# A change to a kernel

A Trainium2 kernel in Tile. Each change is traced through the code before it is run; then its result is given, and at the end why.

## The inputs

From the reference program:

~~~python
D_MODEL = 1024
BATCH = 1
SEQ = 256
DEPTH = 2
GRID_W = 64
CTX_LEN = 256
HEAD_DIM = 64
N_FREQ = HEAD_DIM // 4
ROPE_BASE = 10000.0
Q_BLOCK = 128
BRANCH_WIDTH = D_MODEL // 2
N_BRANCHES = 3
A_Q_HEADS = BRANCH_WIDTH // HEAD_DIM
A_KV_HEADS = 2
A_GROUP = A_Q_HEADS // A_KV_HEADS
B_DV = 128
B_HEADS = BRANCH_WIDTH // B_DV
B_DK = 64
GLA_RANK = 16
GLA_TAU = 16.0
GLA_CHUNK = 64
C_HEADS = BRANCH_WIDTH // (2 * HEAD_DIM)
FFN_DIM = 2816
CONV_WIDTH = 3
ADA_CHUNKS = 6
EPS = 1e-6
PROJ_SIZES = (
    A_Q_HEADS * HEAD_DIM, A_KV_HEADS * HEAD_DIM, A_KV_HEADS * HEAD_DIM,
    B_HEADS * B_DK, B_HEADS * B_DK, B_HEADS * B_DV, B_HEADS * B_DV,
    2 * GLA_RANK,
    C_HEADS * 2 * HEAD_DIM, C_HEADS * 2 * HEAD_DIM, C_HEADS * 2 * HEAD_DIM,
    N_BRANCHES * D_MODEL,
)
PROJ_TOTAL = sum(PROJ_SIZES)
SPLIT_POINTS = tuple(int(v) for v in np.cumsum(PROJ_SIZES)[:-1])
kernel_name = 'hybrid_gated_parallel_mixer_dit_block'
_drawn_inputs = setup_inputs
def setup_inputs(seed: int = 0) -> dict:
    key = jax.random.key(seed)
    ks = jax.random.split(key, 20)
    nrm = jax.random.normal
    f = jnp.float32
    return {
        'x': nrm(ks[0], (BATCH, SEQ, D_MODEL), f),
        'c': nrm(ks[1], (BATCH, D_MODEL), f),
        'ctx': nrm(ks[2], (BATCH, CTX_LEN, D_MODEL), f),
        'c_ctx': nrm(ks[3], (D_MODEL,), f),
        'ada_w': nrm(ks[4], (DEPTH, D_MODEL, ADA_CHUNKS * D_MODEL), f) * (0.5 * D_MODEL ** -0.5),
        'ada_b': 0.02 * nrm(ks[5], (DEPTH, ADA_CHUNKS * D_MODEL), f),
        'norm_g': 1.0 + 0.05 * nrm(ks[6], (DEPTH, 4, D_MODEL), f),
        'w_in': nrm(ks[7], (DEPTH, D_MODEL, PROJ_TOTAL), f) * D_MODEL ** -0.5,
        'qk_norm_a': 1.0 + 0.05 * nrm(ks[8], (DEPTH, 2, HEAD_DIM), f),
        'gla_w_decay': nrm(ks[9], (DEPTH, 2, GLA_RANK, B_HEADS * B_DK), f) * GLA_RANK ** -0.5,
        'gla_b_decay': 0.1 * nrm(ks[10], (DEPTH, 2, B_HEADS * B_DK), f),
        'gla_norm': 1.0 + 0.05 * nrm(ks[11], (DEPTH, B_DV), f),
        'diff_lambda': 0.1 * nrm(ks[12], (DEPTH, 4, HEAD_DIM), f),
        'diff_norm': 1.0 + 0.05 * nrm(ks[13], (DEPTH, 2 * HEAD_DIM), f),
        'w_branch': nrm(ks[14], (DEPTH, N_BRANCHES, BRANCH_WIDTH, D_MODEL), f) * BRANCH_WIDTH ** -0.5,
        'w_out': nrm(ks[15], (DEPTH, D_MODEL, D_MODEL), f) * D_MODEL ** -0.5,
        'w_ffn_in': nrm(ks[16], (DEPTH, D_MODEL, 2 * FFN_DIM), f) * D_MODEL ** -0.5,
        'ffn_conv_w': nrm(ks[17], (DEPTH, CONV_WIDTH, FFN_DIM), f) * CONV_WIDTH ** -0.5,
        'ffn_conv_b': 0.02 * nrm(ks[18], (DEPTH, FFN_DIM), f),
        'w_ffn_out': nrm(ks[19], (DEPTH, FFN_DIM, D_MODEL), f) * FFN_DIM ** -0.5,
    }
def setup_inputs(seed=0):
    import zlib
    import numpy as np
    out = dict(_drawn_inputs(seed))
    spreads = {}
    factors = {'qk_norm_a': 8.0,
     'gla_b_decay': 4.379,
     'gla_norm': 3.958,
     'diff_lambda': 4.279,
     'diff_norm': 3.148,
     'ffn_conv_b': 7.532}
    for name, (base, spread) in spreads.items():
        noise = np.random.default_rng([zlib.crc32(name.encode()), seed]).standard_normal(out[name].shape)
        drawn = base * np.exp(spread * noise) if base else spread * noise
        out[name] = __import__('jax').numpy.asarray(drawn.astype(out[name].dtype))
    for name, factor in factors.items():
        out[name] = (out[name] * factor).astype(out[name].dtype)
    return out
~~~

## The kernel

This version passes the check below. Parts that the changes do not touch are left out, as marked.

~~~python
import math
from contextlib import ExitStack, nullcontext
from functools import partial
from itertools import chain, islice
import numpy as np
import concourse.bass as bass
import concourse.tile as tile
from concourse import mybir
F32 = mybir.dt.float32
F32R = mybir.dt.float32r
I32 = mybir.dt.int32
AF = mybir.ActivationFunctionType
ALU = mybir.AluOpType
AX = mybir.AxisListType
P = 128
D = 1024
KD = D // P
SEQ = 256
CTX = 256
T = SEQ + CTX
DEPTH = 2
HD = 64
GRID_W = 64
N_FREQ = 16
ROPE_BASE = 10000.0
FFN = 2816
NF = FFN // P
CH = 64
EPS = 1e-6
VW = (272, 272, 320, 320)
VFROM = (0, 272, 544, 864)
WCH = 1024
MM_BANKS = 3
VK = ((0, 3), (3, 6), (6, 8))
OFF = {"qa": 0, "ka": 512, "va": 640, "qb": 768, "kb": 1024, "vb": 1280, "gb": 1792,
       "rb": 2304, "qc": 2336, "kc": 2848, "vc": 3360, "gt": 3872}
SLICED = (("kb", 0), ("kb", 1), ("qb", 0), ("qb", 1), ("gb", 0), ("gb", 1))
V_VB, V_RB, V_VA, V_VC = 0, 512, 0, 128
C_ID, C_COS, C_SIN, C_HO, C_TRI, C_TRSF, C_TRSB, C_N = 0, 128, 384, 640, 672, 928, 1056, 1184
L_G, L_AB, L_CW, L_CB, L_GQ, L_GK, L_GLA, L_DIF, L_LAM, L_N = 0, 32, 80, 146, 168, 169, 170, 171, 172, 428
# ... lines 41 to 67 left out
def weight_offsets():
    off, at = {}, 0
    for key, n in weight_plan():
        off[key] = (at, n)
        at += P * n
    return off, at
def stationary(w):
    k, c = w.shape
    return w.reshape(k // P, P, c).transpose(1, 0, 2).reshape(P, -1)
# ... lines 77 to 105 left out
def shape_constants():
    c = np.zeros((P, C_N), np.float32)
    t = np.arange(P)
    same = (t[:, None] // CH) == (t[None, :] // CH)
    le = t[:, None] <= t[None, :]
    ge = t[:, None] >= t[None, :]
    c[:, C_ID:C_ID + P] = np.eye(P)
    c[:, C_TRI:C_TRI + P] = (same & le) / 16.0
# ... lines 114 to 128 left out
def pack_small(l, norm_g, ada_b, conv_w, conv_b, qk_g, gla_g, lam, diff_g):
    v = np.empty((P, L_N), np.float32)
    v[:, L_G:L_G + 32] = norm_g[l].reshape(4 * KD, P).T
    v[:, L_AB:L_AB + 48] = ada_b[l].reshape(48, P).T
    v[:, L_CW:L_CW + 66] = conv_w[l].reshape(3 * NF, P).T
    v[:, L_CB:L_CB + 22] = conv_b[l].reshape(NF, P).T
    v[:, L_GQ] = np.tile(qk_g[l, 0], 2)
    v[:, L_GK] = np.tile(qk_g[l, 1], 2)
    v[:, L_GLA] = gla_g[l]
    v[:, L_DIF] = diff_g[l]
    v[:, L_LAM:L_LAM + 256] = lam[l].reshape(1, 256)
    return v
def pack_decay(l, w, b):
    a = np.zeros((33, 4, 2, HD), np.float32)
    for s in range(2):
        a[16 * s:16 * s + 16, :, s, :] = w[l, s].reshape(16, 4, HD)
        a[32, :, s, :] = b[l, s].reshape(4, HD)
    a = a.reshape(33, 512)
    return np.concatenate([a[:32], a[:32], a, a[32:]])
class Net:
    def __init__(self, ctx, tc, x, ctxt, cc, consts, masks, small, decay, wflat, ada, adat, ada0, out):
# ... lines 150 to 153 left out
        pool = lambda name, **k: ctx.enter_context(tc.tile_pool(name=name, **k))
# ... lines 155 to 162 left out
        self.ccs = cp.tile([P, KD, 2], F32, name="ccs")
        nc.sync.dma_start(self.ccs, cc)
        self.ident = cp.tile([P, P], F32, name="ident")
        self.S = [cp.tile([P, L_LAM], F32, name=f"S{l}") for l in range(DEPTH)]
        self.C = cp.tile([P, C_TRI - C_COS], F32, name="C")
        self.mhalf = cp.tile([P, 16], F32, name="mhalf")
        nc.vector.memset(self.mhalf, -0.5)
        self.ones = cp.tile([P, 32], F32, name="ones")
        nc.vector.memset(self.ones, 1.0)
        self.MV = [cp.tile([P, 48, 2], F32, name=f"MV{l}") for l in range(DEPTH)]
        nc.gpsimd.memset(self.MV[1], 0.0)
        self.G = [{k: cp.tile([P, KD, 2], F32, name=f"{k}{l}") for k in ("A1", "G1", "A2", "G2")} for l in range(DEPTH)]
        self.lam = [cp.tile([P, 1], F32, name=f"lam{l}") for l in range(DEPTH)]
        self.gdif = [cp.tile([P, 1], F32, name=f"gdif{l}") for l in range(DEPTH)]
        self.ggla = [cp.tile([P, 1], F32, name=f"ggla{l}") for l in range(DEPTH)]
        self.scol = cp.tile([P, KD, 32], F32, name="scol")
        nc.vector.memset(self.scol, 0.0)
        e = self.sm.tile([P, KD, 2], F32, tag="cc", name="cce")
        nc.scalar.activation(e, self.ccs, AF.Exp, scale=-1.0)
        e2 = self.sm.tile([P, KD, 2], F32, tag="cc", name="cce2")
        nc.vector.tensor_scalar_add(e2, e, 1.0)
        e3 = self.sm.tile([P, KD, 2], F32, tag="cc", name="cce3")
        nc.vector.reciprocal(e3, e2)
        nc.vector.tensor_mul(self.scol[:, :, 0:2], self.ccs, e3)
        self.sdram = pool("dram", bufs=1, space=bass.MemoryType.DRAM).tile([2, D], F32, name="sdram")
    def silu_out(self):
        nc = self.nc
        tp = self.ps()[:KD, :2 * P]
        for g in range(2):
            nc.tensor.transpose(tp[:, g * P:(g + 1) * P], self.scol[:, :, g], self.ident)
        for g in range(2):
            s = self.sm.tile([P, P], F32, tag="arow", name=self.nm("sout"), bufs=2)[:KD]
            nc.vector.tensor_copy(s, tp[:, g * P:(g + 1) * P])
            nc.gpsimd.dma_start(self.sdram[g].rearrange("(k p) -> k p", p=P), s)
    def silu_rows(self, pool, streams):
        rows = pool.tile([P, len(streams), D], F32, tag="srow", name=self.nm("srow"), bufs=1)
        for i, g in enumerate(streams):
            self.nc.gpsimd.dma_start(rows[:, i], self.sdram[g].partition_broadcast(P))
        return rows
    def first_constants(self):
        self.nc.sync.dma_start(self.ident, self.d["consts"][:, C_ID:C_ID + P])
        self.nc.sync.dma_start(self.S[0], self.d["small"][0, :, :L_LAM])
    def later_constants(self):
        self.nc.sync.dma_start(self.S[1], self.d["small"][1, :, :L_LAM])
        self.nc.sync.dma_start(self.C, self.d["consts"][:, C_COS:C_TRI])
        for l in range(DEPTH):
            self.lambdas(l)
        self.silu_out()
    def nm(self, s):
        self.n += 1
        return f"{s}_{self.n}"
    def raw(self, n):
        return self.wp.tile([P, WCH], F32, tag="raw", name=self.nm("raw"), bufs=5)[:, :n]
    def ps(self):
        return self.psp.tile([P, 512], F32, tag="ps", name=self.nm("ps"))
    def mm(self):
        return self.mmp.tile([P, 512], F32, tag="mm", name=self.nm("mm"))
    def st(self, n=4):
        return self.sm.tile([P, 8], F32, tag="st", name=self.nm("st"), bufs=24)[:, :n]
    def lambdas(self, l):
# ... lines 223 to 226 left out
        pr = self.sm.tile([P, 2, HD], F32, tag="lamp", name=self.nm("lamp"), bufs=1)
# ... lines 228 to 236 left out
        nc.vector.tensor_scalar_mul(self.gdif[l], self.S[l][:, L_DIF:L_DIF + 1], 1.0 - init)
    def ada_unit(self, l, cols, raw=None):
        nc = self.nc
        bank = self.ps()
# ... lines 241 to 243 left out
        for k2 in range(0, KD, kb):
# ... lines 245 to 249 left out
            for k in range(kb):
                for j in range(nj):
                    nc.tensor.matmul(acc[32 * j:32 * j + 32, :], self.scol[:, k2 + k, :], r[:, k, j * P:(j + 1) * P],
                                     start=k2 + k == 0, stop=k2 + k == KD - 1, skip_group_check=True)
            yield 460
        self.ada_turn(l, cols, bank)
    def ada_turn(self, l, cols, bank):
        nc = self.nc
        nj = sum(n for _, n in cols) // P
        rows = self.sm.tile([P, P], F32, tag="arow", name=self.nm("arow"), bufs=2)
        nc.vector.tensor_copy(rows[:32 * nj], bank[:32 * nj, :P])
        tp = bank[:, P:P + 32 * nj]
        nc.tensor.transpose(tp, rows[:32 * nj], self.ident[:32 * nj, :32 * nj])
        self.ada_end(l, cols, tp.rearrange("p (j r) -> p j r", j=nj)[:, :, 0:2])
    def ada_end(self, l, cols, src):
        nc = self.nc
        j = 0
        for c0, n in cols:
            b, w = c0 // P, n // P
            nc.vector.tensor_tensor(self.MV[l][:, b:b + w, :], src[:, j:j + w], self.S[l][:, L_AB + b:L_AB + b + w].unsqueeze(2).to_broadcast([P, w, 2]), ALU.add)
            j += w
            kind, m0 = divmod(b, KD)
            self.ada_gains(l, kind, m0, m0 + w)
    def ada_gains(self, l, kind, m0, m1):
        nc = self.nc
        w = m1 - m0
        mv = self.MV[l][:, KD * kind + m0:KD * kind + m1, :]
        gain = lambda i: self.S[l][:, L_G + KD * i + m0:L_G + KD * i + m1].unsqueeze(2).to_broadcast([P, w, 2])
        if kind in (1, 4):
            nc.vector.scalar_tensor_tensor(self.G[l]["A1" if kind == 1 else "A2"][:, m0:m1, :], mv, 1.0, gain(kind // 2), ALU.add, ALU.mult)
        elif kind in (2, 5):
            nc.vector.tensor_tensor(self.G[l]["G1" if kind == 2 else "G2"][:, m0:m1, :], mv, gain(1 if kind == 2 else 3), ALU.mult)
    def ada_units(self, l, units):
        return chain(*(self.ada_unit(l, ((512 * i, 512),)) for i in units))
    def ada_dots(self, pool, blocks, streams):
        nc = self.nc
        rows = self.silu_rows(pool, streams)
        for l, b in blocks:
            r = self.raw(D)
            nc.sync.dma_start(r, self.d["adat"][l, b])
            for i, g in enumerate(streams):
                junk = pool.tile([P, D], mybir.dt.bfloat16, tag="junk", name=self.nm("adot"), bufs=1)
                nc.vector.tensor_tensor_reduce(junk, r, rows[:, i], 1.0, self.S[l][:, L_AB + b:L_AB + b + 1], ALU.mult, ALU.add, self.MV[l][:, b, g:g + 1])
            if b % KD == KD - 1 and 1 in streams:
                self.ada_gains(l, b // KD, 0, KD)
            yield 1500
    def weights(self, key, urgent=True):
        nc = self.nc
        at, n = self.woff[key]
        raw = self.raw(n)
        nc.sync.dma_start(raw, self.d["wflat"][at:at + P * n].rearrange("(p f) -> p f", p=P))
        with self.tc.high_priority() if urgent else nullcontext():
            h = self.wp.tile([P, WCH], F32R, tag="wh", name=self.nm("wh"))[:, :n]
            nc.scalar.copy(h, raw)
            lo = self.wp.tile([P, WCH], F32R, tag="wl", name=self.nm("wl"))[:, :n]
            nc.vector.tensor_sub(lo, raw, h.bitcast(F32))
        return h, lo
    def split(self, h, lo, x):
        self.nc.scalar.copy(h, x)
        self.nc.vector.tensor_sub(lo, x, h.bitcast(F32))
    def proj(self, ps, w, xh, xl, nk, first=True, last=True):
        wh, wl = w
        for k in range(nk):
            a, b = wh[:, k * P:(k + 1) * P], wl[:, k * P:(k + 1) * P]
            self.nc.tensor.matmul(ps, a, xh(k), start=first and k == 0, stop=False)
            self.nc.tensor.matmul(ps, a, xl(k), start=False, stop=False)
            self.nc.tensor.matmul(ps, b, xh(k), start=False, stop=last and k == nk - 1)
    def proj_steps(self, ps, w, xh, xl, nk):
        n = ps.shape[1]
        for k in range(nk):
            self.proj(ps, [a[:, k * P:(k + 1) * P] for a in w], lambda i: xh(k), lambda i: xl(k), 1, k == 0, k == nk - 1)
            yield 1.25 * n
    def rstd(self, ms, n):
        r = self.st(n)
        self.nc.gpsimd.tensor_tensor(r, ms, self.mhalf[:, :n], ALU.pow)
        return r
    def square_sums(self, junk, x, out):
        self.nc.scalar.activation(junk, x, AF.Square, scale=D ** -0.5, accum_out=out)
    def rms(self, junk, x):
        s, ms = self.st(1), self.st(1)
        self.square_sums(junk, x, s)
        self.nc.gpsimd.tensor_scalar_add(ms, s, EPS)
        return self.rstd(ms, 1)
    def scaled(self, dst, r, src):
        self.nc.scalar.activation(dst[:, :D // 2], src[:, :D // 2], AF.Copy, scale=r)
        self.nc.vector.tensor_scalar_mul(dst[:, D // 2:], src[:, D // 2:], r)
    def prenorm(self, tp, l, ms, hn, k, boff, dst):
        nc = self.nc
        ps = self.ps().rearrange("p (i c) -> p i c", i=2)
        todo = [(m, g) for m in ms for g in hn]
        with self.tc.high_priority():
            for i, (m, g) in enumerate(todo):
                for t in range(2):
                    nc.tensor.transpose(ps[:, i, t * P:(t + 1) * P], hn[g][t][:, m * P:(m + 1) * P], self.ident)
        for i, (m, g) in enumerate(todo):
            a, b = self.G[l][k][:, m, g:g + 1], self.MV[l][:, boff + m, g:g + 1]
            c = slice(g * CTX, (g + 1) * CTX)
            nc.scalar.activation(dst[0][:, m, c], ps[:, i], AF.Identity, bias=b, scale=a)
            t = tp.tile([P, SEQ], F32, tag="nt", name=self.nm("nt"), bufs=2)
            nc.vector.tensor_scalar(t, ps[:, i], a, b, ALU.mult, ALU.add)
            (nc.gpsimd if i % 2 else nc.vector).tensor_sub(dst[1][:, m, c], t, dst[0][:, m, c].bitcast(F32))
    def norm_in(self, tp, l, g, hs, k, boff, dst):
        hn = [tp.tile([P, D], F32, tag="yg", name=self.nm("hn"), bufs=4) for _ in hs]
        for t in range(2):
            self.scaled(hn[t], self.rms(hn[t], hs[t]), hs[t])
        for m in range(0, KD, 2):
            self.prenorm(tp, l, (m, m + 1), {g: hn}, k, boff, dst)
    def gate_rows(self, fp, l, k, g):
        nc = self.nc
        out = fp.tile([P, D], F32, tag="grow", name=self.nm("grow"), bufs=2)
        for half in range(2):
            ps = self.ps()
            for j in range(4):
                nc.tensor.transpose(ps[:, j * P:(j + 1) * P], self.G[l][k][:, 4 * half + j, g:g + 1].to_broadcast([P, P]), self.ident)
            nc.scalar.copy(out[:, half * 512:(half + 1) * 512], ps)
        return out
    def post_half(self, tp, y, gain, i, s, yg):
        c = slice(512 * i, 512 * i + 512)
        self.square_sums(tp.tile([P, 512], F32, tag="junk", name=self.nm("junk"), bufs=1), y, s[:, i:i + 1])
        self.nc.vector.tensor_mul(yg[:, c], y, gain[:, c])
    def post_end(self, s, yg, h):
        ms = self.st(1)
        self.nc.gpsimd.tensor_scalar(ms, s[:, 0:1], s[:, 1:2], EPS, ALU.add, ALU.add)
        self.nc.vector.scalar_tensor_tensor(h, yg, self.rstd(ms, 1), h, ALU.mult, ALU.add)
    def outputs(self, key, nk, x, tp, gains, order, fill=iter(())):
        y, part = {}, {}
        def half(i, gs):
            for g in gs:
                y[g] = [(self.mm if 2 * i + t < MM_BANKS and g == order[0] and len(order) > 1 else self.ps)() for t in range(2)]
            last = nk - (4 if i and (gs[0] or nk == KD) else 0)
            for k in range(0, last, 2):
                w = self.weights((*key, i, k))
                if i == 0:
                    next(fill, None)
                for j in range(2):
                    for g in gs:
# ... lines 386 to 393 left out
            for g in gs:
                for t in range(2):
                    self.post_half(tp, y[g][t], gains[g], i, *part[g, t])
        for g in order:
            for t in range(2):
                part[g, t] = self.st(2), tp.tile([P, D], F32, tag="yg", name=self.nm("yg"), bufs=4)
        half(0, order)
        for g in order:
            half(1, (g,))
        return part
    def tokens_proj(self, ps, x, w, first, last):
        (xh, xl), (wh, wl) = x, w
        self.nc.tensor.matmul(ps, xh, wh, start=first, stop=False)
        self.nc.tensor.matmul(ps, xh, wl, start=False, stop=False)
        self.nc.tensor.matmul(ps, xl, wh, start=False, stop=last)
    def rope(self, wk, x):
        nc = self.nc
        sh = wk.tile([P, SEQ], F32, tag="sh", name=self.nm("sh"), bufs=2)
        nc.vector.stream_shuffle(sh, x, [(i + 16) % 32 for i in range(32)])
        t = wk.tile([P, SEQ], F32, tag="rt", name=self.nm("rt"), bufs=2)
        nc.vector.tensor_mul(t, sh, self.C[:, C_SIN - C_COS:C_SIN - C_COS + SEQ])
        nc.gpsimd.tensor_mul(x, x, self.C[:, :SEQ])
        nc.vector.tensor_add(x, x, t)
    def stacked(self, wk, x, tag, bufs):
        nc = self.nc
        y = wk.tile([P, 2, x.shape[1]], F32R, tag=tag, name=self.nm(tag), bufs=bufs)
        for e in range(2):
            own, other = slice(HD * e, HD * e + HD), slice(HD - HD * e, P - HD * e)
            nc.scalar.copy(y[own, e, :], x[own])
            nc.vector.tensor_sub(y[other, e, :], x[own], y[own, e, :].bitcast(F32))
        return y
    def doubled(self, wk, x, tag, bufs, low_twice):
        nc = self.nc
        h = wk.tile([P, 2, x.shape[1]], F32R, tag=f"{tag}h", name=self.nm(tag), bufs=bufs)
        lo = wk.tile([P, 2, x.shape[1]], F32R, tag=f"{tag}l", name=self.nm(tag), bufs=bufs)
        for e in range(2):
            own, other = slice(HD * e, HD * e + HD), slice(HD - HD * e, P - HD * e)
            for o in (own, other):
                nc.scalar.copy(h[o, e, :], x[own])
                if o is own or low_twice:
                    nc.vector.tensor_sub(lo[o, e, :], x[own], h[own, e, :].bitcast(F32))
                else:
                    nc.gpsimd.memset(lo[o, e, :].bitcast(F32), 0.0)
        return h, lo
    def scores(self, parts):
        s = self.ps()[:, :parts[0][1].shape[1]]
        for i, (q, k) in enumerate(parts):
            self.nc.tensor.matmul(s, q, k, start=i == 0, stop=i == len(parts) - 1)
        return s
    def transposed(self, wk, p, nkeys, eng):
        nc = self.nc
        tp = self.ps()
        for k in range(nkeys // P):
            nc.tensor.transpose(tp[:, k * P:(k + 1) * P], p[:, k * P:(k + 1) * P], self.ident)
        pt = wk.tile([P, 512], F32, tag="pt", name=self.nm("pt"), bufs=3)[:, :nkeys]
        if eng:
            nc.scalar.copy(pt, tp[:, :nkeys])
        else:
            nc.vector.tensor_copy(pt, tp[:, :nkeys])
        return pt
    def headnorm(self, wk, o, rs):
        nc = self.nc
        nq = o.shape[1]
        on = wk.tile([P, nq, P], F32, tag="on", name=self.nm("on"), bufs=1)
        nc.vector.tensor_tensor(on, o, rs.unsqueeze(2).to_broadcast([P, nq, P]), ALU.mult)
        sq = wk.tile([P, nq, P], F32, tag="osq", name=self.nm("osq"), bufs=1)
        nc.scalar.activation(sq, on, AF.Square)
        ss = self.st(nq)
        nc.vector.reduce_sum(ss, sq, axis=AX.X)
        ms = self.st(nq)
        nc.gpsimd.tensor_scalar(ms, ss, 1.0 / P, EPS, ALU.mult, ALU.add)
        r = self.rstd(ms, nq)
        nc.vector.tensor_tensor(on, on, r.unsqueeze(2).to_broadcast([P, nq, P]), ALU.mult)
        return on
    def headnorm_out(self, on, yh, yl, gain):
        nc = self.nc
        nq = on.shape[1]
        tp = self.ps()[:, :nq * P]
        for q in range(nq):
            nc.tensor.transpose(tp[:, q * P:(q + 1) * P], on[:, q, :], self.ident)
        nc.scalar.activation(yh, tp, AF.Copy, scale=gain)
        nc.vector.scalar_tensor_tensor(yl, tp, gain, yh.bitcast(F32), ALU.mult, ALU.subtract)
    def vproj(self, l, u, V, blocks, tiles=range(4)):
        nc = self.nc
        uh, ul = u
        for b in blocks:
            ws = [self.weights((l, "v", b, i)) for i in range(len(VK))]
            n = VW[b]
            for t in tiles:
                ps = self.mm()[:, :n]
                for k in range(KD):
                    h, lo = ws[k // 3]
                    c = slice((k % 3) * n, (k % 3 + 1) * n)
                    tt = slice(t * P, (t + 1) * P)
                    nc.tensor.matmul(ps, uh[:, k, tt], h[:, c], start=k == 0, stop=False)
                    nc.tensor.matmul(ps, uh[:, k, tt], lo[:, c], start=False, stop=False)
# ... lines 490 to 492 left out
    def uproj(self, key, u, c0, c1):
        uh, ul = u
        ps = self.mm()[:, :c1 - c0]
        self.proj(ps, self.weights(key), lambda k: uh[:, k, c0:c1], lambda k: ul[:, k, c0:c1], KD)
        return ps
    def uproj_steps(self, key, u, c0, c1):
        uh, ul = u
        ps = self.mm()[:, :c1 - c0]
        yield from self.proj_steps(ps, self.weights(key), lambda k: uh[:, k, c0:c1], lambda k: ul[:, k, c0:c1], KD)
        return ps
    def head_scale(self, wk, ps, n):
        nc = self.nc
        nt = n // P
        sq = wk.tile([P, T], F32, tag="sq", name=self.nm("sq"), bufs=1)[:, :n]
        nc.scalar.activation(sq, ps, AF.Square)
        bank = self.ps()
        for t in range(nt):
            nc.tensor.matmul(bank[:, 2 * t:2 * t + 2], sq[:, t * P:(t + 1) * P], self.C[:, C_HO - C_COS:C_HO - C_COS + 2], start=True, stop=True, skip_group_check=True)
        ms = self.st(2 * nt)
        nc.vector.tensor_scalar(ms, bank[:, :2 * nt], 1.0 / HD, EPS, ALU.mult, ALU.add)
        return self.rstd(ms, 2 * nt)
    def softmax_unit(self, wk, s, nk, bias, scale, acc):
        p = wk.tile([P, 512], F32, tag="p", name=self.nm("p"), bufs=4)[:, :nk]
        self.nc.scalar.activation(p, s, AF.Exp, bias=bias, scale=scale, accum_out=acc)
        return p
    def broadcast(self, r, nt):
        bc = self.ps()[:, :nt * P]
        for t in range(nt):
            for e in range(2):
                self.nc.tensor.matmul(bc[HD * e:HD * e + HD, t * P:(t + 1) * P], r[:, 2 * t + e:2 * t + e + 1].to_broadcast([P, HD]), self.ident,
                                      start=True, stop=True, skip_group_check=True)
        return bc
    def attention_a(self, l, wk, u, V, yA, q0, nq):
        nc = self.nc
        nqt = nq // P
        keys = lambda q: CTX if q0 + q * P < CTX else T
        ps = self.uproj((l, "ka", 0), u, 0, T)
        rk = self.head_scale(wk, ps, T)
        kx = wk.tile([P, T], F32, tag="x", name=self.nm("kx"), bufs=2)
        nc.scalar.activation(kx, ps, AF.Copy, scale=self.S[l][:, L_GK:L_GK + 1])
        yield 5200
        nc.vector.tensor_mul(kx, kx, self.broadcast(rk, 4))
        self.rope(wk, kx[:, CTX:])
        kh, kl = self.doubled(wk, kx, "k", 1, True)
        def prepare(m):
            ps = self.uproj((l, "qa", m), u, q0, q0 + nq)
            rq = self.head_scale(wk, ps, nq)
            sc = self.st(2 * nqt)
            nc.vector.tensor_scalar_mul(sc, rq, HD ** -0.5)
            qx = wk.tile([P, T], F32, tag="x", name=self.nm("qx"), bufs=2)[:, :nq]
            nc.scalar.activation(qx, ps, AF.Copy, scale=self.S[l][:, L_GQ:L_GQ + 1])
            self.rope(wk, qx[:, nq - SEQ:])
            return self.stacked(wk, qx, "qs", 2), sc
        def part(q, nk, pp, o, m):
            pt = [self.transposed(wk, p, nk, e) for e, p in enumerate(pp)]
            yield 0.8 * nk
            v = slice(V_VA + m // 2 * HD, V_VA + (m // 2 + 1) * HD)
            for k in range(nk // P):
                for e in range(2):
                    nc.tensor.matmul(o[HD * e:HD * e + HD, q * P:(q + 1) * P], V[:, k, v], pt[e][:, k * P:(k + 1) * P],
                                     start=k == 0, stop=k == nk // P - 1, skip_group_check=True)
        def end(m, o, sums):
            rs = self.st(2 * nqt)
            nc.vector.reciprocal(rs, sums)
            bc = self.broadcast(rs, nqt)
            y = wk.tile([P, T], F32, tag="on", name=self.nm("on"), bufs=1)[:, :nq]
            nc.scalar.copy(y, bc)
            nc.vector.tensor_mul(y, y, o)
            self.split(yA[0][:, m, :], yA[1][:, m, :], y)
        ready = prepare(0)
        yield 10 * nq
        for m in range(4):
            qs, sc = ready
            o = self.ps()[:, :nq]
            sums = self.st(2 * nqt)
            for q in range(nqt):
                nk = keys(q)
                pp = []
                for e in range(2):
                    i = 2 * q + e
                    s = self.scores([(qs[:, e, q * P:(q + 1) * P], k[:, m // 2, :nk]) for k in (kh, kl)])
                    mx = self.st(1)
                    nc.vector.reduce_max(mx, s, axis=AX.X)
                    nb = self.st(1)
                    nc.vector.scalar_tensor_tensor(nb, mx, -1.0, sc[:, i:i + 1], ALU.mult, ALU.mult)
                    pp.append(self.softmax_unit(wk, s, nk, nb, sc[:, i:i + 1], sums[:, i:i + 1]))
                    yield 2.5 * nk
                if q:
                    yield from part(*late)
                late = (q, nk, pp, o, m)
                if q == 0 and m < 3:
                    ready = prepare(m + 1)
                    yield 10 * nq
            yield from part(*late)
            end(m, o, sums)
            yield 500
    def attention_c(self, l, wk, u, V, yC, q0, nq):
        nc = self.nc
        nqt = nq // P
        keys = lambda q: CTX if q0 + q * P < CTX else T
        def prepare(m):
            kx = wk.tile([P, T], F32, tag="x", name=self.nm("kx"), bufs=2)
            nc.scalar.copy(kx, self.uproj((l, "kc", m), u, 0, T))
            self.rope(wk, kx[:, CTX:])
            ks = self.stacked(wk, kx, "ks", 1 + self.deep)
            qx = wk.tile([P, T], F32, tag="x", name=self.nm("qx"), bufs=2)[:, :nq]
            nc.scalar.copy(qx, self.uproj((l, "qc", m), u, q0, q0 + nq))
            self.rope(wk, qx[:, nq - SEQ:])
            return ks, *self.doubled(wk, qx, "q", 2, False)
        def part(p, nk, m, q, o, sums):
            pt = self.transposed(wk, p, nk, q % 2)
            yield 0.58 * nk
            for k in range(nk // P):
                nc.tensor.matmul(o[:, q, :], pt[:, k * P:(k + 1) * P], V[:, k, V_VC + m * P:V_VC + (m + 1) * P], start=k == 0, stop=k == nk // P - 1, skip_group_check=True)
            if q == nqt - 1:
                self.on = m, self.headnorm(wk, o, sums)
        def end(m, on):
            self.headnorm_out(on, yC[0][:, m, :], yC[1][:, m, :], self.gdif[l])
        self.on = None
        ready = prepare(0)
        yield 5200 + 10 * nq
        late = None
        for m in range(4):
            ks, qh, ql = ready
            o = self.ps()[:, :nq].rearrange("p (q w) -> p q w", q=nqt)
            sums = self.st(2 * nqt)
            rs = self.st(2 * nqt)
            for q in range(nqt):
                nk = keys(q)
                pp = []
                for e in range(2):
                    cq = slice(q * P, (q + 1) * P)
                    s = self.scores([(x[:, e, cq], ks[:, e, :nk]) for x in (qh, ql)])
                    mx = self.st(1)
                    nc.vector.reduce_max(mx, s, axis=AX.X)
                    nb = self.st(1)
                    nc.vector.tensor_scalar_mul(nb, mx, -HD ** -0.5)
                    i = e * nqt + q
                    pp.append(self.softmax_unit(wk, s, nk, nb, HD ** -0.5, sums[:, i:i + 1]))
                    nc.vector.reciprocal(rs[:, i:i + 1], sums[:, i:i + 1])
                c = self.st(1)
                nc.vector.scalar_tensor_tensor(c, sums[:, q:q + 1], rs[:, nqt + q:nqt + q + 1], self.lam[l], ALU.mult, ALU.mult)
                nc.vector.tensor_scalar_mul(c, c, -1.0)
                nc.vector.scalar_tensor_tensor(pp[0], pp[1], c, pp[0], ALU.mult, ALU.add)
                yield 3.4 * nk
                if self.on and q:
                    end(*self.on)
                    self.on = None
                if late:
                    yield from part(*late)
                late = (pp[0], nk, m, q, o, rs[:, :nqt])
                if m < 3 and q == nqt - 1:
                    ready = prepare(m + 1)
                    yield 0.92 * (5200 + 10 * nq)
        yield from part(*late)
        yield 2000
        end(*self.on)
    def heads_twice(self, wk, kind, ps, sc):
        nc = self.nc
        n = ps.shape[1]
        d = wk.tile([P, 2, n], F32, tag=kind, name=self.nm(kind), bufs=2)
        for e in range(2):
            for half in range(2):
                src = ps[HD * e:HD * e + HD, :]
                to = d[HD * half:HD * half + HD, e, :]
                if half:
                    nc.scalar.mul(to, src, sc)
# ... lines 660 to 662 left out
    def gla_decay(self, l, ek, V):
        nc = self.nc
        t0 = ek.tile([P, 512], F32, tag="ee", name=self.nm("t0"), bufs=2)
        nc.gpsimd.dma_start(t0, self.d["consts"][:, C_TRI:])
        tri = ek.tile([P, 512], F32R, tag="tri", name=self.nm("tri"))
        nc.vector.tensor_copy(tri, t0)
        raw = ek.tile([P, 512], F32, tag="ee", name=self.nm("w2"), bufs=2)[:98]
        nc.gpsimd.dma_start(raw, self.d["decay"][l])
        w2 = ek.tile([P, 512], F32R, tag="ee", name=self.nm("w2"), bufs=2)[:98]
        nc.scalar.copy(w2, raw)
        nc.vector.tensor_sub(w2[64:97], raw[64:97], w2[64:97].bitcast(F32))
        rT = ek.tile([P, T], F32R, tag="ee", name=self.nm("rT"), bufs=2)[:98]
# ... lines 675 to 681 left out
        gh = ek.tile([P, 4, 512], F32R, tag="gh", name=self.nm("gh"))
        gl = ek.tile([P, 4, 512], F32R, tag="gl", name=self.nm("gl"))
        e = ek.tile([P, 4, 512], F32, tag="ke", name=self.nm("e"))
        z = []
        for t in range(4):
            z.append(self.ps())
            nc.tensor.matmul(z[t], rT[:, t * P:(t + 1) * P], w2, start=True, stop=True)
            nc.scalar.activation(e[:, t, :], z[t], AF.Abs)
        nc.scalar.activation(e, e, AF.Exp, scale=-1.0)
# ... lines 691 to 695 left out
    def gla(self, l, wk, ek, V, decay, Q, K, gs, yB, full, q0):
        nc = self.nc
        gh, gl, tri = decay
        mask = wk.tile([P, 2 * P], I32, tag="mask", name=self.nm("mask"))
        nc.gpsimd.dma_start(mask, self.d["masks"])
        atm = [[wk.tile([P, 2 * P], F32, tag=f"atm{i}{s}", name=self.nm("atm")) for s in range(2)] for i in range(2)]
        enm = [wk.tile([P, 2, 2 * P], F32, tag=f"enm{i}", name=self.nm("enm")) for i in range(2)]
        qdm = wk.tile([P, 2, 2, P], F32, tag="qdm", name=self.nm("qdm"))
        for x in (*atm[0], *atm[1], *enm, qdm):
            nc.gpsimd.memset(x, 0.0)
        kT = ek.tile([P, 4, 4 * HD], F32, tag="kT", name=self.nm("kT")).rearrange("p t (h d) -> p t h d", h=4)
# ... lines 707 to 712 left out
        ke = ek.tile([P, 4, 512], F32, tag="ke", name=self.nm("ke"))
        hsd = lambda a: a.rearrange("p (h s d) -> p h s d", h=4, s=2)
        for t in range(4):
            ge = self.ps()
            for s in range(2):
                for i, x in enumerate((gh, gl)):
                    nc.tensor.matmul(hsd(ge)[:, :, s, :], tri[:, 256 + P * s:256 + P * (s + 1)], hsd(x[:, t, :])[:, :, s, :],
                                     start=i == 0, stop=i == 1, skip_group_check=True)
            ee = ek.tile([P, 512], F32, tag="ee", name=self.nm("ee"), bufs=2)
            nc.scalar.activation(ee, ge, AF.Exp)
            nc.vector.tensor_tensor(hsd(ke[:, t, :]), hsd(ee), kT[:, t].unsqueeze(2).to_broadcast([P, 4, 2, HD]), ALU.mult)
            yield 450
        carry = ek.tile([P, 4, 4 * HD], F32, tag="kT", name=self.nm("carry"))[:, :, :P]
        one = lambda k: wk.tile([P, 2 * P], F32, tag="out" if k in ("sq", "on", "y") else k, name=self.nm(k), bufs=1 if k == "as" else 2)
        halves = ((slice(0, HD), slice(0, P)), (slice(HD, P), slice(P, 2 * P)))
        tl = lambda t: slice(t * P, (t + 1) * P)
        tail = None
        def finish(on, h, g):
            tp = self.ps()[:, :2 * P]
            for t in range(2):
                nc.tensor.transpose(tp[:, tl(t)], on[:, tl(t)], self.ident)
            cc = slice(g * CTX - q0, (g + 1) * CTX - q0)
            y = one("y")
            nc.vector.scalar_tensor_tensor(y, tp, self.ggla[l], gs[:, h, cc], ALU.mult, ALU.mult)
            self.split(yB[0][:, h, cc], yB[1][:, h, cc], y)
        for g in range(2):
            want = full or g == 1
            for h in range(4):
                hc = slice(h * P, (h + 1) * P)
                v = lambda t: V[:, 2 * g + t, V_VB + h * P:V_VB + (h + 1) * P]
                go = self.ps()
                G = go.rearrange("p (t c) -> p t c", t=2)
                for t in range(2):
                    for i, x in enumerate((gh, gl)):
                        nc.tensor.matmul(G[:, t, :], x[:, 2 * g + t, hc], tri[:, 0:256], start=i == 0, stop=i == 1, skip_group_check=True)
                xy = [self.ps() for _ in range(2)]
                us = [b[:, :2 * P].rearrange("p (t e) -> p t e", t=2) for b in xy]
                for t in range(2):
                    for ci in range(2):
                        r = slice(CH * ci, CH * ci + CH)
                        nc.tensor.matmul(us[ci][:, t, :], ke[r, 2 * g + t, hc], v(t)[r], start=True, stop=True, skip_group_check=True)
                ep = one("ep")
                p2 = lambda x: x.rearrange("p (t c) -> p t c", t=2)
                for r, c in halves:
                    nc.scalar.activation(p2(ep)[r], G[r, :, c], AF.Exp)
                if want:
                    em = enm[h % 2]
                    for s, (r, c) in enumerate(halves):
                        nc.scalar.activation(p2(em[:, s])[r], G[r, :, c], AF.Exp, scale=-1.0)
                    for s, eng in enumerate((nc.gpsimd, nc.vector)):
                        r = halves[s][0]
                        eng.tensor_mul(em[r, s, :], em[r, s, :], K[h // 2][r, h % 2, g * CTX:(g + 1) * CTX])
                    qd = one("qd")
                    nc.vector.tensor_mul(qd, ep, Q[h // 2][:, h % 2, g * CTX - q0:(g + 1) * CTX - q0])
                    for ci in range(2):
                        c = slice(CH * ci, CH * ci + CH)
                        nc.gpsimd.tensor_copy(qdm[:, ci, :, c], p2(qd)[:, :, c])
                    yield 3250
                    if tail:
                        tail()
                        tail = None
                    at = [b[:, 2 * P:] for b in xy]
                    for t in range(2):
                        for s in range(2):
                            nc.tensor.matmul(at[s][:, tl(t)], em[:, s, tl(t)], qd[:, tl(t)], start=True, stop=True, skip_group_check=True)
                    am = atm[h % 2]
                    for s in range(2):
# ... lines 780 to 782 left out
                ss = wk.tile([P, 4, P], F32, tag="ss", name=self.nm("ss"), bufs=2)
# ... lines 784 to 789 left out
                for i in range(4 - g):
                    for c, r, to in ((i, slice(0, HD), ss[:HD, i + 1, :] if i < 3 else carry[:HD, h, :]),
                                     (3 - i, slice(HD, P), ss[HD:, 2 - i, :] if i < 3 else carry[HD:, h, :])):
                        t, ci = divmod(c, 2)
                        at_end = P * t + CH * ci + (CH - 1 if r.start == 0 else 0)
# ... lines 795 to 800 left out
                for t in range(2):
                    nc.tensor.matmul(o[:, t, :], as_[:, tl(t)], v(t), start=True, stop=False, skip_group_check=True)
                    for ci in range(2):
                        nc.tensor.matmul(o[:, t, :], qdm[:, ci, t, :], ss[:, 2 * t + ci, :], start=False, stop=ci == 1, skip_group_check=True)
                sq = one("sq")
                s2 = self.st(2)
# ... lines 807 to 810 left out
                r = self.rstd(ms, 2)
                on = one("on")
                nc.vector.tensor_tensor(p2(on), o, r.unsqueeze(2).to_broadcast([P, 2, P]), ALU.mult)
                tail = partial(finish, on, h, g)
                yield 1600
        tail()
    def gate_b(self, gs, m, ps):
        nc = self.nc
        nc.scalar.activation(gs[:, m, :], ps, AF.Tanh, scale=0.5)
        nc.vector.scalar_tensor_tensor(gs[:, m, :], gs[:, m, :], 1.0, ps, ALU.add, ALU.mult)
    def gates_b(self, l, u, gs, ms, q0, nq):
        for m in ms:
            ps = yield from self.uproj_steps((l, "gb", m), u, q0, q0 + nq)
            self.gate_b(gs, m, ps)
    def gates(self, l, sp, u, upto, q0, nq):
        while len(self.sig) < upto:
            n, d = divmod(len(self.sig), KD)
            ps = yield from self.uproj_steps((l, "gt", (1, 0, 2)[n], d), u, q0, q0 + nq)
            self.sig.append(sp.tile([P, nq], F32, tag="sig", name=self.nm("sig"), bufs=4 * T // nq))
            self.nc.scalar.activation(self.sig[-1], ps, AF.Tanh, scale=0.5)
    def merge(self, l, sp, u, i, y, acc, q0, nq, mg=None):
        nc = self.nc
        ahead = 4 * T // nq - 1
        for d in range(KD):
            yield from self.gates(l, sp, u, min(KD * i + d + 1 + ahead, 3 * KD), q0, nq)
            s = self.sig[KD * i + d]
            pb = self.mm()[:, :nq]
            yield from self.proj_steps(pb, self.weights((l, "br", (1, 0, 2)[i], d)), lambda k: y[0][:, k, :], lambda k: y[1][:, k, :], 4)
            if i == 0:
                nc.vector.scalar_tensor_tensor(acc[:, d, :], s, 1.0, pb, ALU.add, ALU.mult)
            else:
                nc.vector.scalar_tensor_tensor(s, s, 1.0, pb, ALU.add, ALU.mult)
                nc.gpsimd.tensor_add(acc[:, d, :], acc[:, d, :], s)
            if mg is not None:
                nc.scalar.mul(mg[0][:, d, :], acc[:, d, :], 0.5)
                nc.vector.scalar_tensor_tensor(mg[1][:, d, :], acc[:, d, :], 0.5, mg[0][:, d, :].bitcast(F32), ALU.mult, ALU.subtract)
    @staticmethod
    def mix(a, b, ratio):
        due = 0.0
        for c in a:
            yield c
            due += c * ratio
            while due > 0:
                f = next(b, None)
                if f is None:
                    break
                due -= f
                yield f
        yield from b
    @staticmethod
    def beside(a, b, every=4900):
        due = 0.0
        for c in a:
            yield c
            due += c
            while due >= every:
                due -= every
                next(b, None)
        for _ in b:
            pass
    def weave(self, lead, fill, ratio):
        for _ in self.mix(lead, fill, ratio):
            pass
    def ffn_pair(self, l, fp, j, v, a, c0, n, q0, share=False, urgent=True):
# ... lines 875 to 882 left out
        t = fp.tile([P, T], F32, tag="ft", name=self.nm("ft"), bufs=2)[:, :n]
# ... lines 884 to 897 left out
    def act(self):
        return [self.ap.tile([P, KD, T], F32R, tag=f"act{i}", name=self.nm("act")) for i in range(2)]
    def layer(self, l, u, finish):
        nc, tc = self.nc, self.tc
        full = l < DEPTH - 1
        self.deep = not full
        q0, nq = (0, T) if full else (CTX, SEQ)
        groups = (0, 1) if full else (1,)
        near, far = ("left", "right") if full else ("right", "left")
        pool = lambda n, side=near: tc.tile_pool(name=f"{n}{l}", bufs=1, reuse_waits="tile", side=side)
        split = lambda p, n: [p.tile([P, 4, nq], F32R, name=self.nm(n)) for _ in range(2)]
        run = lambda it: [None for _ in it]
        left, right = ExitStack(), ExitStack()
        with ExitStack() as gst, ExitStack() as bst:
# ... lines 912 to 915 left out
            gs = wk.tile([P, 4, nq], F32, tag="gs", name=self.nm("gs"))
# ... lines 917 to 923 left out
            V = [st.enter_context(pool(n, side)).tile([P, 4, w], F32, name=self.nm(n)) for st, n, side, w in ((gst, "vb", near, 2 * VW[0]), (right, "va", far, 2 * VW[2]))]
# ... lines 925 to 938 left out
            acc = ap.tile([P, KD, nq], F32, name=self.nm("acc"))
# ... lines 940 to 947 left out
            if full:
                self.hL = self.ctx.enter_context(pool("hl", far)).tile([P, 2, D], F32, name="hL")
# ... lines 950 to 952 left out
            mg = [gp.tile([P, KD, nq], F32R, name=self.nm("mg")) for i in range(2)]
# ... lines 954 to 958 left out
        if full:
            hC = fp.tile([P, 2, D], F32, name=self.nm("hC"))
# ... lines 961 to 964 left out
        def gains():
            yield
            for g in groups:
                rows[g] = self.gate_rows(fp, l, "G1", g)
                yield
        early = range(3 if full else 0)
        at = lambda g: slice(g * CTX - q0, (g + 1) * CTX - q0)
        part = self.outputs((l, "wo"), KD, lambda g, k: (mg[0][:, k, at(g)], mg[1][:, k, at(g)]), fp, rows, groups, gains())
        mst.close()
        ada = chain(self.ada_units(l + 1, range(2)), *(self.ada_dots(fp, [(l, b) for b in range(40, 48)] + [(l + 1, b) for b in range(8, 40 if g else 16)], (g,)) for g in range(2))) if full else self.ada_units(l, range(10, 12))
        for _ in range(8 if full else 12):
            next(ada, None)
        ast = ExitStack()
        apool = ast.enter_context(pool("a", far))
        a = {}
        def new(j):
            if j not in a:
                a[j] = [apool.tile([P, SEQ], F32, name=self.nm("ac")) if full else None, *(apool.tile([P, SEQ], F32R, name=self.nm("al")) for _ in range(2))]
            return a[j]
        for g in groups:
            for t in range(2):
                self.post_end(*part[g, t], hs[g][t])
            self.norm_in(fp, l, g, hs[g], "A2", 24, v)
            for j in early:
                self.ffn_pair(l, fp, j, v, new(j), g * CTX, CTX, q0, True, j >= 2)
        due = 0
        for j in range(NF):
            if j not in early:
                self.ffn_pair(l, fp, j, v, new(j), q0, nq, q0, urgent=full or j >= 4)
                due += 2.7 if j < NF - 2 else 0
                while due >= 1:
                    due -= 1
                    next(ada, None)
        rows = {g: self.gate_rows(fp, l, "G2", g) for g in groups}
        if full:
            u = self.act()
        def inner(g, k):
            if g:
                return a[k][1:]
            h, lo = (fp.tile([P, CTX], F32R, tag=n, name=self.nm(n), bufs=2) for n in ("ah", "al"))
            nc.scalar.copy(h, a[k][0])
            nc.gpsimd.tensor_sub(lo, a[k][0], h.bitcast(F32))
            return h, lo
        part = self.outputs((l, "fo"), NF, inner, fp, rows, groups[::-1], ada)
        run(ada)
        ast.close()
        def finish(g):
            for t in range(2):
                self.post_end(*part[g, t], hs[g][t])
                if not full:
                    nc.sync.dma_start(self.d["out"][t * P:(t + 1) * P, :], hs[g][t])
            if full:
                self.norm_in(fp, l + 1, g, hs[g], "A1", 0, u)
            if g == groups[0]:
                fst.close()
        finish(1)
        return u, finish
    def startup(self, u, qp, gs, st, pool):
        nc = self.nc
        with pool("start") as sp:
            raw = lambda n: sp.tile([P, 1024], F32, tag="araw", name=self.nm("araw"), bufs=6)
            xs = sp.tile([P, 4, D], F32, name="xs")
# ... lines 1027 to 1046 left out
            for t in range(4):
                h, ms = xs[:, t], self.st(1)
                junk = sp.tile([P, D], F32, name=self.nm("junk"), bufs=2, tag="junk")
# ... lines 1050 to 1072 left out
        K = [self.heads_twice(ek, "kb", acc[m], 1.0) for m in range(2)]
        Q = [self.heads_twice(qp, "qb", acc[2 + m], HD ** -0.5) for m in range(2)]
# ... lines 1075 to 1077 left out
    def run(self):
        u, finish = self.act(), None
        for l in range(DEPTH):
            u, finish = self.layer(l, u, finish)
def kernel(**inputs):
# ... lines 1083 to 1102 left out
    aps = {n: nc.dram_tensor(f"in_{n}", v.shape, mybir.dt.from_np(v.dtype), kind="ExternalInput").ap() for n, v in arrays.items()}
    aps["out"] = nc.dram_tensor("out_y", (SEQ, D), F32, kind="ExternalOutput").ap()
# ... lines 1105 to 1110 left out
~~~

## The check

Each version is built for the chip and then run in the instruction-level simulator with its race detector on. The run must end, and the outputs must be finite and agree with the reference within bounds. A version can fail by a data race, a semaphore race, a deadlock, NaN or inf, wrong values, a read of memory that it has not written, or a refusal by the build. The simulator fills memory that was never written with NaN and refuses most reads of bytes that still belong to an earlier tile. Tile gives a tile its slot at its first write; tiles of one tag take their slots in the order in which the code first writes them, while other ready work may be reordered; a deadlock over slots is found when the kernel is built.

## Change 1, to the kernel above

~~~diff
--- before.py
+++ after.py
@@ -440,12 +440,12 @@
         for i, (q, k) in enumerate(parts):
             self.nc.tensor.matmul(s, q, k, start=i == 0, stop=i == len(parts) - 1)
         return s
-    def transposed(self, wk, p, nkeys, eng):
+    def transposed(self, wk, p, nkeys, eng, bufs=3):
         nc = self.nc
         tp = self.ps()
         for k in range(nkeys // P):
             nc.tensor.transpose(tp[:, k * P:(k + 1) * P], p[:, k * P:(k + 1) * P], self.ident)
-        pt = wk.tile([P, 512], F32, tag="pt", name=self.nm("pt"), bufs=3)[:, :nkeys]
+        pt = wk.tile([P, 512], F32, tag="pt", name=self.nm("pt"), bufs=bufs)[:, :nkeys]
         if eng:
             nc.scalar.copy(pt, tp[:, :nkeys])
         else:
@@ -527,15 +527,17 @@
         nqt = nq // P
         keys = lambda q: CTX if q0 + q * P < CTX else T
         ps = self.uproj((l, "ka", 0), u, 0, T)
+        yield 5200
         rk = self.head_scale(wk, ps, T)
         kx = wk.tile([P, T], F32, tag="x", name=self.nm("kx"), bufs=2)
         nc.scalar.activation(kx, ps, AF.Copy, scale=self.S[l][:, L_GK:L_GK + 1])
-        yield 5200
+        yield 900
         nc.vector.tensor_mul(kx, kx, self.broadcast(rk, 4))
         self.rope(wk, kx[:, CTX:])
         kh, kl = self.doubled(wk, kx, "k", 1, True)
         def prepare(m):
             ps = self.uproj((l, "qa", m), u, q0, q0 + nq)
+            yield 10 * nq
             rq = self.head_scale(wk, ps, nq)
             sc = self.st(2 * nqt)
             nc.vector.tensor_scalar_mul(sc, rq, HD ** -0.5)
@@ -543,14 +545,6 @@
             nc.scalar.activation(qx, ps, AF.Copy, scale=self.S[l][:, L_GQ:L_GQ + 1])
             self.rope(wk, qx[:, nq - SEQ:])
             return self.stacked(wk, qx, "qs", 2), sc
-        def part(q, nk, pp, o, m):
-            pt = [self.transposed(wk, p, nk, e) for e, p in enumerate(pp)]
-            yield 0.8 * nk
-            v = slice(V_VA + m // 2 * HD, V_VA + (m // 2 + 1) * HD)
-            for k in range(nk // P):
-                for e in range(2):
-                    nc.tensor.matmul(o[HD * e:HD * e + HD, q * P:(q + 1) * P], V[:, k, v], pt[e][:, k * P:(k + 1) * P],
-                                     start=k == 0, stop=k == nk // P - 1, skip_group_check=True)
         def end(m, o, sums):
             rs = self.st(2 * nqt)
             nc.vector.reciprocal(rs, sums)
@@ -559,11 +553,26 @@
             nc.scalar.copy(y, bc)
             nc.vector.tensor_mul(y, y, o)
             self.split(yA[0][:, m, :], yA[1][:, m, :], y)
-        ready = prepare(0)
-        yield 10 * nq
+        out = {}
+        def turn(m, q, nk, pp, sums):
+            return m, q, nk, [self.transposed(wk, p, nk, e, 4) for e, p in enumerate(pp)], sums
+        def values(m, q, nk, pt, sums):
+            if q == 0:
+                out[m] = self.ps()[:, :nq]
+            o = out[m]
+            v = slice(V_VA + m // 2 * HD, V_VA + (m // 2 + 1) * HD)
+            for k in range(nk // P):
+                for e in range(2):
+                    nc.tensor.matmul(o[HD * e:HD * e + HD, q * P:(q + 1) * P], V[:, k, v], pt[e][:, k * P:(k + 1) * P],
+                                     start=k == 0, stop=k == nk // P - 1, skip_group_check=True)
+            if q == nqt - 1:
+                self.late = partial(end, m, o, sums)
+        self.late = None
+        ready = yield from prepare(0)
+        yield 500
+        fresh = turned = None
         for m in range(4):
             qs, sc = ready
-            o = self.ps()[:, :nq]
             sums = self.st(2 * nqt)
             for q in range(nqt):
                 nk = keys(q)
@@ -577,15 +586,25 @@
                     nc.vector.scalar_tensor_tensor(nb, mx, -1.0, sc[:, i:i + 1], ALU.mult, ALU.mult)
                     pp.append(self.softmax_unit(wk, s, nk, nb, sc[:, i:i + 1], sums[:, i:i + 1]))
                     yield 2.5 * nk
-                if q:
-                    yield from part(*late)
-                late = (q, nk, pp, o, m)
+                if self.late:
+                    self.late()
+                    self.late = None
+                    yield 500
+                if turned:
+                    values(*turned)
+                    yield 0.4 * nk
+                turned = turn(*fresh) if fresh else None
+                yield 0.4 * nk
+                fresh = m, q, nk, pp, sums
                 if q == 0 and m < 3:
-                    ready = prepare(m + 1)
-                    yield 10 * nq
-            yield from part(*late)
-            end(m, o, sums)
-            yield 500
+                    ready = yield from prepare(m + 1)
+                    yield 500
+        values(*turned)
+        turned = turn(*fresh)
+        yield 1500
+        values(*turned)
+        yield 1500
+        self.late()
     def attention_c(self, l, wk, u, V, yC, q0, nq):
         nc = self.nc
         nqt = nq // P
@@ -635,13 +654,13 @@
                 nc.vector.tensor_scalar_mul(c, c, -1.0)
                 nc.vector.scalar_tensor_tensor(pp[0], pp[1], c, pp[0], ALU.mult, ALU.add)
                 yield 3.4 * nk
-                if self.on and q:
+                if late:
+                    yield from part(*late)
+                if self.on and q == nqt // 2:
                     end(*self.on)
                     self.on = None
-                if late:
-                    yield from part(*late)
                 late = (pp[0], nk, m, q, o, rs[:, :nqt])
-                if m < 3 and q == nqt - 1:
+                if m < 3 and q == (0 if self.deep else nqt - 1):
                     ready = prepare(m + 1)
                     yield 0.92 * (5200 + 10 * nq)
         yield from part(*late)
~~~

### Trace

1. The hunks, in order.
- `transposed`: new argument `bufs`, default 3, for tag "pt".
- `attention_a` head: a yield between `uproj` (tag "mm") and its readers `head_scale` and `kx`; the same inside `prepare`, now a generator.
- `part` removed.
- `turn` (transposes, "pt" with 4 slots) and `values` (matmuls into `out[m]`, tag "ps") added; `end` is deferred through `self.late`.
- Main loop: a three-stage pipeline of softmax, `turn`, `values`; touches "p", "pt", "ps", "st", "qs", "x".
- `attention_c`: `end` moves behind `part` and to `q == nqt // 2`; `prepare(m + 1)` moves to q=0 when `self.deep`.

2. Loop of `attention_a`, last layer: q0=256, nq=256, nqt=2, nk=512. Each trip runs scores, late, values, turn.
- (0,0): nothing pending; fresh=(0,0).
- (0,1): turn(0,0).
- (1,0): values(0,0) creates `out[0]`; turn(0,1).
- (1,1): values(0,1) sets late=end(0); turn(1,0).
- (2,0): end(0); values(1,0); turn(1,1).
- (2,1): values(1,1), late=end(1). (3,0): end(1); values(2,0). (3,1): values(2,1), late=end(2); turn(3,0); fresh=(3,1).
- Tail: `values(*turned)` is (3,0); turn(3,1); `values(*turned)` is (3,1), and `q == nqt - 1` runs `self.late = partial(end, m, o, sums)` with m=3; `self.late()` runs end(3).

Is end(2) ever called? It was stored in trip (3,1), after that trip's `if self.late:` test. The tail has no such test before the second `values`, which replaces it. With nqt=2, end(2) is never traced.

3. The same loop in layer 0: nq=512, nqt=4. `values` lags the softmax by two trips. values(m,3) runs in trip (m+1,1) and end(m) in (m+1,2). So end(2) runs in (3,2). The tail runs values(3,2), values(3,3), end(3). All four heads finish, so the loss is confined to the last layer.

4. What follows from the lost end(2)? The only printed writer of `yA` is `self.split(yA[0][:, m, :], yA[1][:, m, :], y)` in `end`. `merge` reads `y[0][:, k, :]` and `y[1][:, k, :]` through `proj_steps(..., 4)`, so k=0..3. Slice k=2 of both tiles is unwritten in layer 1. The line of `layer` that hands `yA` to `merge` is left out; the printed `split` helper makes `[P, 4, nq]` F32R tiles of this shape, and no printed line clears them.

5. What do those bytes hold? The layer's pools open with `reuse_waits="tile"` on sides `near` and `far`, which swap between layers, and layer 0 has filled and closed pools on both sides (V, `acc`, `mg`, the `a[j]` tiles). The slots given to `yA` in layer 1 get their first write from end(0), slice 0. Slice 2, 1 KiB a partition, most likely lies on bytes that still belong to a tile of layer 0, and the simulator refuses that read. The addresses cannot be formed, since the pool order is left out.

6. `out[2]` in layer 1 is written by matmuls and never read. Its last access is its last write, so its slot is released then and no later "ps" tile waits for ever on it. `sums` for m=2 likewise has writers only.

7. Slots of "p", `bufs=4`. Trip n writes two tiles before turn(n-1) reads the previous two, so four are live. Trip n+1 takes the slots of trip n-1, whose transposes were traced in trip n. Four is enough, with none spare.

8. Slots of "pt". values(n-2) is traced before turn(n-1), so at most four tiles overlap and 4 slots hold them. Do both attentions share one `wk`, so that the tag sees `bufs=4` and `bufs=3`? The pool lines are left out, so the answer is not on the page. Growth is 2 KiB a partition; the total cannot be formed. A refusal by the build remains possible here.

9. Slots of "st", `bufs=24`, layer 0. `sums` for m lives from (m,0) to end(m) in (m+1,2). Count the writes after its own: six further trips at 4 tiles each (`mx`, `nb` twice) give 24 through (m+1,2), plus the rest of (m,0), plus two `prepare` calls at 3 each, plus the next `sums` and, from m=1 on, `rs` of end(m-1). That is over 30, above 24. Does this deadlock? Slots come from a free pool as tiles are released, and `mx`, `nb` are released once their softmax ran. The long-lived ones are two `sums`, two `sc`, and `rs`. The count of live tiles stays far under 24, so no cycle follows from the order alone.

10. Banks of "ps". `out[m]` lives from values(m,0) to end(m), and end(m) is traced before values(m+1,0) in the same trip. One `o` is live, as before, beside `s`, `tp`, `bc`. `start=k == 0` on e=0 covers partitions 0-63 and on e=1 partitions 64-127. The Trainium skill, "PSUM — Partial Sum Buffer", states that a first matmul clears bits only over the quadrants it writes and leaves data alone, so the two groups are independent and finished q columns survive.

11. The new yields leave an "mm" tile unread while the woven generator traces its own projections. `MM_BANKS = 3`: one is held here, one by the filler's `proj_steps`, and the reader is traced at the next resume. One bank remains. `self.sig` waits depend on `merge`, which the left-out weave arranges.

12. `attention_c`, nqt=2. part(m,1) runs in (m+1,0) and sets `self.on`; q=0 is not 1, so no end. In (m+1,1), part(m+1,0) leaves `self.on` alone, then end(m) runs. For m=2 that is trip (3,1). The tail runs part(3,1), then `end(*self.on)`. With nqt=4, end(m) runs in (m+1,2), before part(m+1,3) rewrites tag "on" with `bufs=1`. All heads finish.

13. Early `prepare` when deep. `ks` has `1 + self.deep` = 2 slots and `qh`, `ql` have 2. prepare(m+1) at (m,0) writes the slot of head m-1, whose last scores were traced in (m-1,1), while head m keeps the other for (m,1). In layer 0, with one `ks` slot, the call stays at `nqt - 1`, after the last scores of head m.

14. Weighing. Steps 7 and 9 to 13 close. Step 8 leaves a possible refusal that no printed line shows. The fault of step 2 is certain on every schedule: in the last layer end(2) of `attention_a` is dropped, and the branch projection in `merge` reads `yA[0][:, 2, :]` unwritten. By step 5 those bytes most likely belong to an earlier tile, so the forecast is a refused read.

Verdict before the run: it reads memory that it has not written, or goes out of bounds (chance of passing: 2 in 100).

### Result

The version read memory that it had not written, or went out of bounds.

~~~text
RuntimeError: Attempt to read data for sbuf tensor yA_2222_10670 (id: 1817) accessed memory that's potentially conflicting with
  - ep_2202_10551 (line 745, 
~~~

## Trying a fix

Step 2 found it: the dropped end(2) leaves slice 2 of yA_2222_10670 (id 1817) unwritten. Against step 5's guess, the conflicting ep_2202_10551, line 745, is `gla`'s "ep" tile, likely of the same layer, its name counter being only 20 lower. The message is cut there.

~~~diff
--- before.py
+++ after.py
@@ -600,4 +600,8 @@
                     ready = yield from prepare(m + 1)
                     yield 500
+        if self.late:
+            self.late()
+            self.late = None
+            yield 500
         values(*turned)
         turned = turn(*fresh)
~~~

In the last layer the tail now runs end(2) before values(3,0) creates `out[3]`, as the loop does for earlier heads, so all four slices of `yA` are written and one `out` bank is live. In layer 0 `self.late` is None there and nothing changes. The patch adds no tag or space. What remains is a fault the refused read hid, such as a race or wrong value in the woven later code; the other head counts close. Chance of passing: 90 in 100.

The patched version passed the check.

The run confirms that the tail's flush closes the refused read; it does not confirm the layer of the "ep" tile, a guess from the name counter, and the version was not run on a chip. The patch cures the fault: the missing writes of slice 2 are made. It gives up no part of the change. By the code, the same flush between the tail's two `values` calls would also make the missing writes, with `out[2]` and `out[3]` then live together; that form was not run, and the line that sets the number of "ps" banks is left out.

## Why change 1 failed

The deciding rule is the check's: most reads of bytes that still belong to an earlier tile are refused, and this one was. Before the change, `end(m, o, sums)` was called directly after the last `part` of every m, so no stored call could be replaced by a later one.

By the code, a chip would be harmed too (not run): 128 of the branch's 512 channels in the last layer would be stale SBUF contents instead of attention output.

The trace in hindsight. The forecast was right. Step 2 decided it, with step 4 naming the likely reader, which the message does not name.

Step 5 is likely wrong in one guess: "a tile of layer 0". The holder is a tile of `gla`, named 20 names before `yA`, so likely of the same last layer.

Steps 4, 5, 8 and 11 rested on left-out lines. The result settles step 5's doubt: the bytes belonged to an earlier tile and were not fresh. It settles step 8's as well: the build accepted `pt` with 4 slots. The patched version keeps the code of steps 7 to 13, apart from the flush in the tail, and its pass shows no second fault.

To carry over. When a change defers work through a single variable such as `self.late` in a software pipeline, run the tail by hand for every trip count (here nqt = 2 and 4). Check that each stored call is run before the next store.
